# Two-layer hybrid of latent attention, gated linear attention and windowed pooling

A Trainium2 kernel in Tile, and a series of changes to it. Each change is traced through the code, then its result is given.

The kernel runs two layers over 768 tokens, 256 of context and 512 latent, with model width 1024. Each layer projects a normalised and modulated input, stages the projections in DRAM, runs gated linear attention, windowed pooling and eight-head latent attention, then sums three gated branches into `acc`, projects the sum and adds the residual. Many of the matrix products split each fp32 operand into a high and a low `F32R` part and take three matmuls in `mm3`, which accumulate in PSUM; the Scalar and Vector engines evacuate the results and DMAs carry them between SBUF and DRAM. Tiles come from pools in which a tag names a fixed number of slots, and a slot passes to the next tile of its tag once every access to the earlier tile has finished. Tile derives the semaphores from the order in which the code reads and writes tiles.

## The inputs

The reference program's inputs, by name, type and shape:

~~~text
x: float32 [1, 512, 1024]
c: float32 [1, 1024]
ctx: float32 [1, 256, 1024]
c_ctx: float32 [1024]
mod_w: float32 [2, 1024, 3072]
mod_b: float32 [2, 3072]
pre_norm: float32 [2, 1024]
post_norm: float32 [2, 1024]
w_in: float32 [2, 1024, 6592]
mla_q_norm: float32 [2, 256]
mla_w_uq: float32 [2, 256, 768]
mla_kv_norm: float32 [2, 128]
mla_w_ukv: float32 [2, 128, 1024]
pool_w: float32 [2, 4, 128, 128]
pool_scale: float32 [2, 512]
gla_af_w2: float32 [2, 16, 256]
gla_af_b: float32 [2, 256]
gla_ab_w2: float32 [2, 16, 256]
gla_ab_b: float32 [2, 256]
gla_norm: float32 [2, 128]
w_branch_mla: float32 [2, 512, 1024]
w_branch_pool: float32 [2, 512, 1024]
w_branch_gla: float32 [2, 512, 1024]
w_out: float32 [2, 1024, 1024]
~~~

## The kernel

This version passes the check below. Parts that the changes do not touch are left out, as marked.

~~~python
import math
from contextlib import ExitStack, nullcontext
from itertools import chain
import numpy as np
import concourse.tile as tile
from concourse import mybir
from concourse.bass import MemoryType
from concourse._compat import with_exitstack
F32 = mybir.dt.float32
F32R = mybir.dt.float32r
U32 = mybir.dt.uint32
AF = mybir.ActivationFunctionType
ALU = mybir.AluOpType
AX = mybir.AxisListType
P = 128
D = 1024
KD = 8
CTX = 256
LAT = 512
T = CTX + LAT
NT = T // P
DEPTH = 2
EPS = 1e-6
GRID_W = 64
HEADS = 8
GH = 4
ATT_SCALE = 96.0 ** -0.5
URGENT = 3000
LEVELS = (2, 4, 8, 16, 32, 64)
WINDOWS = (2, 4, 8, 16)
BLOCKS = {
# ... lines 32 to 34 left out
BLOCK_START = {}
BLOCK_COLS = []
# ... lines 37 to 40 left out
def hybrid_kernel(ctx, tc, io, out):
    nc = tc.nc
    V, S, G, PE = nc.vector, nc.scalar, nc.gpsimd, nc.tensor
    def opened(name, bufs=2, side=None, space=None):
        kw = {} if space is None else {"space": space}
        return tc.tile_pool(name=name, bufs=bufs, side=side, reuse_waits="tile", **kw)
    offs = {}
    const = ctx.enter_context(tc.tile_pool(name="const", bufs=1))
    stream = ctx.enter_context(tc.tile_pool(name="stream", bufs=4))
    stage = ctx.enter_context(tc.tile_pool(name="stage", bufs=2))
    small = ctx.enter_context(tc.tile_pool(name="small", bufs=4))
    dram = ctx.enter_context(tc.tile_pool(name="dram", bufs=1, space=MemoryType.DRAM))
    psz = ctx.enter_context(tc.tile_pool(name="psz", bufs=2, space=MemoryType.PSUM))
    pst = ctx.enter_context(tc.tile_pool(name="pst", bufs=2, space=MemoryType.PSUM))
    def act(out, in_, func=AF.Copy, **kw):
        return S.activation(out=out, in_=in_, func=func, **kw)
    def tt(out, a, b, op=ALU.mult, eng=None):
        return (eng or V).tensor_tensor(out=out, in0=a, in1=b, op=op)
    def stt(out, a, s, b, op0=ALU.mult, op1=ALU.mult):
        return V.scalar_tensor_tensor(out=out, in0=a, scalar=s, in1=b, op0=op0, op1=op1)
    def split(h, l, src, eng=None):
        act(h, src)
        tt(l, src, h.bitcast(F32), ALU.subtract, eng)
    def mm(out, lhsT, rhs, start, stop):
        PE.matmul(out=out, lhsT=lhsT, rhs=rhs, start=start, stop=stop)
    def mm3(out, lh, ll, rh, rl, start, stop):
        mm(out, lh, rh, start, False)
        mm(out, lh, rl, False, False)
        mm(out, ll, rh, False, stop)
    def rms_scale(ssq, n, width, name):
        ms = small.tile([P, n], F32, tag=f"ms{n}", name=f"ms_{name}", bufs=4 if n == 1 else 2)
        G.tensor_scalar(out=ms, in0=ssq, scalar1=1.0 / width, scalar2=EPS, op0=ALU.mult, op1=ALU.add)
        r = small.tile([P, n], F32, tag=f"r{n}", name=f"r_{name}", bufs=4 if n == 1 else 2)
        G.tensor_tensor(out=r, in0=ms, in1=mhalf[:, 0:n], op=ALU.pow)
        return r
    def load_raw(src, nk, width, name, pool=stream):
        raw = pool.tile([P, nk, width], F32, tag="raw", name=f"raw_{name}", bufs=3 if pool is stream else None)
        nc.sync.dma_start(out=raw, in_=src)
        return raw
    def urgent(key="x"):
        return tc.high_priority(offset=offs.get(key, URGENT)) if offs.get(key, URGENT) else nullcontext()
    def load_split(src, nk, width, name, pool=stream):
        raw = load_raw(src, nk, width, name, pool)
        h = pool.tile([P, nk, width], F32R, tag="wh", name=f"wh_{name}")
        l = pool.tile([P, nk, width], F32R, tag="wl", name=f"wl_{name}")
        with urgent("split"):
            split(h, l, raw)
        return h, l
    def load_block(src, width, name):
        return [load_split(src[:, 4 * i:4 * i + 4, :], 4, width, f"{name}_{i}") for i in range(2)]
    ident = const.tile([P, P], F32, name="ident")
    masks = const.tile([P, 4], F32, name="masks")
    rope = const.tile([P, LAT], F32, name="rope")
    pedge = const.tile([P, 4, 16], F32, name="pedge")
    mhalf = const.tile([P, 4], F32, name="mhalf")
    cmod = const.tile([P, KD, 2], F32, name="cmod")
    csil = const.tile([P, KD, 2], F32, name="csil")
    masks2 = const.tile([P, 2], F32, name="masks2")
# ... lines 99 to 104 left out
    csig = const.tile([P, KD, 2], F32, name="csig")
    act(csig, cmod, AF.Sigmoid)
    tt(csil, cmod, csig)
    chl = const.tile([P, KD, 4], F32R, name="chl")
    act(chl[:, :, 0:2], csil)
    tt(chl[:, :, 2:4], csil, chl[:, :, 0:2].bitcast(F32), ALU.subtract)
    sel = const.tile([4, 2], F32, name="sel")
    tt(sel, ident[0:4, 0:2], ident[0:4, 2:4], ALU.add)
    ones = const.tile([P, 1], F32, name="ones")
    G.memset(ones, 1.0)
    def modulation(l, pool=None):
        cols = const.tile([P, 24, 2], F32, tag=f"mcols{l}", name=f"mcols{l}")
        grow = dram.tile([2, D], F32, name=f"grow{l}")
        mods[l] = (cols, grow)
        modb = small.tile([P, 24], F32, tag="modb", name=f"modb{l}", bufs=1)
        nc.gpsimd.dma_start(out=modb, in_=io["mod_b"][l])
        pre = small.tile([P, KD], F32, tag="pre", name=f"pre{l}", bufs=1)
        nc.gpsimd.dma_start(out=pre, in_=io["pre_norm"][l])
        post = small.tile([P, KD], F32, tag="post", name=f"post{l}", bufs=1)
        nc.gpsimd.dma_start(out=post, in_=io["post_norm"][l])
        def columns(j, pt, streams=2):
            at = slice(2 * j, 2 * j + 2)
            dst = cols[:, at, 0:streams]
            def spread(v, c0):
                return v[:, 2 * j - c0:2 * j - c0 + 2].unsqueeze(2).to_broadcast([P, 2, streams])
            tt(dst, pt[:, :, 0:streams], spread(modb, 0), ALU.add)
            if j >= 8:
                tt(dst, dst, spread(post, 16))
                for st in range(streams):
                    nc.gpsimd.dma_start(out=grow[st].rearrange("(b p) -> p b", p=P)[:, 2 * j - 16:2 * j - 14], in_=dst[:, :, st])
            elif j >= 4:
                stt(dst, dst, 1.0, spread(pre, 8), ALU.add, ALU.mult)
        def chunk_on_pe(j):
            parts = j in (5, 6, 3, 7)
            ps = pst.tile([4 if parts else 2, 256], F32, tag="t", name=f"modps{l}_{j}")
            for half in range(2):
                raw = pool.tile([P, 4, 256], F32, tag="raw", name=f"raw_mod{l}_{j}_{half}", bufs=10)
                nc.sync.dma_start(out=raw, in_=io["mod_w"][l, j][:, 4 * half:4 * half + 4, :])
                if parts:
                    wh = pool.tile([P, 4, 256], F32R, tag="xin", name=f"mwh{l}_{j}_{half}", bufs=6)
                    wl = pool.tile([P, 4, 256], F32R, tag="xin", name=f"mwl{l}_{j}_{half}", bufs=6)
# ... lines 146 to 155 left out
            row = pool.tile([n, 256], F32, tag="modrow", name=f"modrow{l}_{j}")
            act(row, ps)
            pt = psz.tile([P, 2, 2], F32, tag="z", name=f"modt{l}_{j}")
# ... lines 159 to 161 left out
        def chunk_beside_pe(j):
            streams = 2 if j < 8 or l < DEPTH - 1 else 1
            acc = small.tile([P, 2, 256], F32, tag="macc", name=f"macc{l}_{j}", bufs=1)
# ... lines 165 to 183 left out
            pt = psz.tile([P, 2, 2], F32, tag="z", name=f"modt{l}_{j}")
# ... lines 185 to 204 left out
    def gate_rows(l, pool, streams):
        grow = mods[l][1]
        res = []
        for s in range(streams):
            pgt = pool.tile([P, D], F32, tag=f"pg{s}", name=f"pg{l}_{s}", bufs=1)
            nc.gpsimd.dma_start(out=pgt, in_=grow[s].partition_broadcast(P))
            res.append(pgt)
        return res
    def dtile(shape, name, dt=F32):
        return dram.tile(shape, dt, name=name)
    x1_d = dtile([LAT, D], "x1_d")
    def new_hT(l, pool):
        return (pool.tile([P, KD, T], F32R, name=f"hh{l}", bufs=1),
                pool.tile([P, KD, T], F32R, name=f"hl{l}", bufs=1))
    def xhat_tile(xt, xh, pool, name):
        junk = xh if xh is not xt else pool.tile([P, D], F32, tag="junk", name=f"junk_{name}", bufs=1)
        ssq = small.tile([P, 1], F32, tag="ssq", name=f"ssq_{name}")
        act(junk, xt, AF.Square, accum_out=ssq)
        r = rms_scale(ssq, 1, D, name)
        V.tensor_scalar(out=xh, in0=xt, scalar1=r, scalar2=None, op0=ALU.mult)
        return xh
    def affine_split(hT, cols, k, t0, n, st, src, pool, eng=None):
        v = pool.tile([P, 512], F32, tag="hv", name=f"hv_{k}_{t0}", bufs=2)
        (eng or V).tensor_scalar(out=v[:, :n], in0=src, scalar1=cols[:, 8 + k, st:st + 1],
                        scalar2=cols[:, k, st:st + 1], op0=ALU.mult, op1=ALU.add)
        split(hT[0][:, k, t0:t0 + n], hT[1][:, k, t0:t0 + n], v[:, :n])
    def z_A(blk, hT, with_ctx, name, psum=None, tag="z"):
        wh, wl = blk
        res = []
        for t0, n in ((CTX, LAT),) + (((0, CTX),) if with_ctx else ()):
            ps = (psum or psz).tile([P, n], F32, tag=tag, name=f"zA_{name}_{t0}")
            for k in range(KD):
                mm3(ps, wh[:, k, :], wl[:, k, :], hT[0][:, k, t0:t0 + n], hT[1][:, k, t0:t0 + n],
                    k == 0, k == KD - 1)
            res.append((ps, t0, n))
        return res
    def z_B(blk, c0, w, hT, t, name, psum=None, tag="z"):
        ps = (psum or psz).tile([P, w], F32, tag=tag, name=f"zB_{name}_{t}")
        ts = slice(t * P, t * P + P)
        kb = KD // len(blk)
        for k in range(KD):
            wh, wl = blk[k // kb]
            mm3(ps, hT[0][:, k, ts], hT[1][:, k, ts], wh[:, k % kb, c0:c0 + w], wl[:, k % kb, c0:c0 + w],
                k == 0, k == KD - 1)
        return ps
    def wblock(l, name, i):
        return load_split(io["w_in"][l, BLOCK_START[name] + i], KD, P, f"{name}{i}_{l}")
    def stage_out(parts, dst, name, scale=None):
        st = stage.tile([P, T], F32, tag="st", name=f"st_{name}")
        for ps, t0, n in parts:
            if scale is None:
                act(st[:, t0:t0 + n], ps)
            else:
                act(st[:, t0:t0 + n], ps, scale=scale)
        lo = min(p[1] for p in parts)
        nc.gpsimd.dma_start(out=dst[:, lo:T], in_=st[:, lo:T])
    def silu_out(parts, dst, name):
        st = stage.tile([P, T], F32, tag="st", name=f"st_{name}")
        for ps, t0, n in parts:
            act(st[:, t0:t0 + n], ps, AF.Sigmoid)
            tt(st[:, t0:t0 + n], ps, st[:, t0:t0 + n])
        lo = min(p[1] for p in parts)
        nc.gpsimd.dma_start(out=dst[:, lo:T], in_=st[:, lo:T])
    def sigm_out(parts, dst, name):
        st = stage.tile([P, T], F32, tag="st", name=f"st_{name}")
        for ps, t0, n in parts:
            act(st[:, t0:t0 + n], ps, AF.Sigmoid)
        lo = min(p[1] for p in parts)
        nc.gpsimd.dma_start(out=dst[:, lo:T], in_=st[:, lo:T])
    def layer(l, hT, close_hT, side, todo_mod):
        full = l < DEPTH - 1
        other = "left" if side == "right" else "right"
        lo = 0 if full else CTX
        tiles_out = list(range(NT)) if full else list(range(2, NT))
# ... lines 279 to 285 left out
        y_d = {n: dtile([4, P, T], f"y{n}{l}") for n in ("m", "p", "g")}
        def gate_block(nm, i, dst, fn):
            parts = z_A(wblock(l, nm, i), hT, full, f"{nm}{i}_{l}")
            with urgent("evac"):
                fn(parts, dst[i], f"{nm}{i}_{l}")
        def latent_rows(blk):
            pend = []
            def turn_latents(t, c0, lz):
                j0 = c0 // P
                pt = pst.tile([P, 3, P], F32, tag="t", name=f"ltp{l}_{t}")
                for j in range(j0, 3):
                    PE.transpose(out=pt[:, j, :], in_=lz[:, j * P:j * P + P], identity=ident)
                st = stage.tile([P, 3, P], F32, tag="st", name=f"st_qkv{l}_{t}")
                with urgent():
                    act(st[:, j0:], pt[:, j0:])
                nc.gpsimd.dma_start(out=lat_d[j0:3, :, t * P:t * P + P].rearrange("j p t -> p j t"), in_=st[:, j0:])
            for t in chain(tiles_out, () if full else range(2)):
# ... lines 303 to 306 left out
                lz = gl.tile([P, 384], F32, tag="lz", name=f"lz{l}_{t}", bufs=3)
                with urgent():
                    rs = []
                    for a, w in ((0, 256), (256, 128)):
                        if a < c0:
                            continue
                        ssq = small.tile([P, 1], F32, tag="ssq", name=f"lss{l}_{t}_{a}")
# ... lines 314 to 321 left out
        def rows_block(blk, w0, w, dst, c0, tiles, name):
            for t in tiles:
                ps = z_B(blk, w0, w, hT, t, name)
                st = stage.tile([P, w], F32, tag="st", name=f"st_{name}_{t}")
                with urgent():
                    act(st, ps)
                nc.gpsimd.dma_start(out=dst[t * P:t * P + P, c0:c0 + w], in_=st)
# ... lines 329 to 331 left out
        def z_gq():
            for c in range(2):
                parts = z_A(wblock(l, "gq", c), hT, full, f"gq{c}_{l}", psg, "g")
                stage_out(parts, zqk[2 * c:2 * c + 2].rearrange("a p t -> (a p) t"), f"gq{c}_{l}", scale=0.125)
        def z_gk():
            for c in range(2):
                parts = z_A(wblock(l, "gk", c), hT, True, f"gk{c}_{l}", psg, "g")
                stage_out(parts, zqk[4 + 2 * c:6 + 2 * c].rearrange("a p t -> (a p) t"), f"gk{c}_{l}")
        w2 = gl.tile([98, GH * P], F32R, tag="w2", name=f"w2_{l}", bufs=1)
        w2raw = gl.tile([98, GH, 2, 64], F32, tag="am", name=f"w2raw{l}")
        w2low = gl.tile([98, GH * P], F32R, tag="am", name=f"w2low{l}")
# ... lines 343 to 351 left out
        def forget(c):
            ts = slice(c * P, c * P + 2 * P)
            ap_ = gl.tile([P, 2, GH, P], F32, tag="e", name=f"e{l}_{c}", bufs=1)
            pres = []
            for i in range(2):
                pre = pst.tile([P, 2, 2 * P], F32, tag="t", name=f"pre{l}_{c}_{i}")
# ... lines 358 to 375 left out
        afab = gl.tile([98, T], F32R, tag="afab", name=f"afab{l}", bufs=1)
        krs = stage.tile([P, T], F32, tag="st", name=f"krs{l}")
# ... lines 378 to 387 left out
        lmask = gl.tile([P, len(LEVELS), P], U32, tag="lmask", name=f"lmask{l}", bufs=1)
# ... lines 389 to 391 left out
        sin = {c: gl.tile([P, GH, P], F32, tag="sin", name=f"sin{l}_{c}", bufs=NT) for c in range(NT)}
# ... lines 393 to 397 left out
        for i in range(2):
            up = gl.tile([P, 2 * GH, P], F32, tag=f"up{i}", name=f"up{i}_{l}", bufs=1)
            dn = gl.tile([P, 2 * GH, P], F32, tag=f"dn{i}", name=f"dn{i}_{l}", bufs=1)
            for rows, tl, hs in ((b, up, 0), (f, up, 4), (f, dn, 0), (b, dn, 4)):
                G.memset(tl[rows, hs:hs + 4, :], 0.0)
            updn.append((up, dn))
        def carry(rows, c, nxt_):
            n = nxt_[c]
            for h in range(GH):
                stt(sin[n][rows, h, :], sin[c][rows, h, :], tot_t[c][rows, h:h + 1], sin[n][rows, h, :],
                    ALU.mult, ALU.add)
        def gla_tile(c):
# ... lines 410 to 421 left out
            pfx = gl.tile([P, 512], F32, tag="pfx", name=f"pfx{l}_{c}")
            sfx = gl.tile([P, 512], F32, tag="sfx", name=f"sfx{l}_{c}")
            act(pfx, a, AF.Identity, scale=maskf, bias=maskb)
            act(sfx, a, AF.Identity, scale=maskb, bias=maskf)
            def halves(x, m):
                x = x.rearrange("p (b s) -> p b s", s=2 * m)
                return x[:, :, 0:m], x[:, :, m:2 * m]
            def qk_halves(x, m):
                x = x.rearrange("p (e h) t -> p e (h t)", e=2).rearrange("p e (b s) -> p e b s", s=2 * m)
                return x[:, :, :, 0:m], x[:, :, :, m:2 * m]
            def attend(kx, qx, name):
                ps = psg.tile([P, GH, P], F32, tag="g", name=f"lv_{name}")
                for h in range(GH):
                    mm(ps[:, h, :], kx[:, 4 + h, :], qx[:, h, :], True, True)
                return ps
            if with_out:
                kd = gl.tile([P, GH, P], F32, tag="ku", name=f"kd{l}_{c}")
                tt(kd, up[:, 4:8, :], dn[:, 4:8, :], ALU.add, eng=G)
                pqk = gl.tile([P, 2 * GH, P], F32, tag="pqk", name=f"pqk1{l}_{c}")
# ... lines 441 to 447 left out
                am = gl.tile([P, GH, P], F32, tag="am", name=f"am{l}_{c}")
# ... lines 449 to 451 left out
            for li, m in enumerate((1,) + LEVELS):
# ... lines 453 to 456 left out
                if lvl:
                    pqk = gl.tile([P, 2 * GH, P], F32, tag="pqk", name=f"pqk{m}{l}_{c}")
# ... lines 459 to 465 left out
                if m < 64:
                    nt = gl.tile([P, nb], F32, tag=f"tot{m}", name=f"tot{m}{l}_{c}")
                else:
                    nt = gl.tile([P, nb], F32, tag="totc", name=f"totc{l}_{c}", bufs=NT)
# ... lines 470 to 473 left out
                if m == 32:
                    vt = gl.tile([P, 512], F32, tag="v", name=f"v{l}_{c}", bufs=2)
                    nc.gpsimd.dma_start(out=vt, in_=v_d[ts, :])
                if m == 64:
                    pf, sf = (x.rearrange("p (h t) -> p h t", h=GH) for x in (pfx, sfx))
                    ku = gl.tile([P, GH, P], F32, tag="ku", name=f"ku{l}_{c}")
                    tt(ku[f], dn[f, 4:8, :], sf[f])
                    tt(ku[b], up[b, 4:8, :], pf[b])
                    if with_out:
                        qt = gl.tile([P, GH, P], F32, tag="qt", name=f"qt{l}_{c}", bufs=len(tiles_out))
# ... lines 484 to 490 left out
            if with_out:
                o_ps = psg.tile([P, GH, P], F32, tag="g", name=f"op{l}_{c}")
                for h in range(GH):
                    mm(o_ps[:, h, :], am[:, h, :], vt[:, h * P:h * P + P], True, True)
                o = gl.tile([P, GH, P], F32, tag="o", name=f"o{l}_{c}", bufs=len(tiles_out))
# ... lines 496 to 498 left out
            kt_ps = pst.tile([P, GH, P], F32, tag="t", name=f"ktp{l}_{c}")
            for h in range(GH):
                PE.transpose(out=kt_ps[:, h, :], in_=ku[:, h, :], identity=ident)
            kut = gl.tile([P, GH, P], F32, tag="kut", name=f"kut{l}_{c}", bufs=1)
            act(kut, kt_ps)
            yield
            u_ps = psg.tile([P, GH, P], F32, tag="g", name=f"up{l}_{c}")
# ... lines 506 to 538 left out
        gnorm = gl.tile([P, 1], F32, tag="gnorm", name=f"gnorm{l}", bufs=1)
# ... lines 540 to 544 left out
        def gla_rows(c):
            ps = psg.tile([P, GH, P], F32, tag="g", name=f"int{l}_{c}")
            for h in range(GH):
                mm(ps[:, h, :], qt_t[c][:, h, :], sin[c][:, h, :], True, True)
            o = o_t[c]
            tt(o, ps, o, ALU.add)
            sq = gl.tile([P, GH, P], F32, tag="ku", name=f"osq{l}_{c}")
            act(sq, o, AF.Square)
            ssq = small.tile([P, GH], F32, tag="ssq4", name=f"ossq{l}_{c}", bufs=2)
            V.tensor_reduce(out=ssq, in_=sq, axis=AX.X, op=ALU.add)
            r = rms_scale(ssq, GH, 128, f"o{l}_{c}")
            tt(o, o, r.unsqueeze(2).to_broadcast([P, GH, P]))
        def gla_out(c):
            ts = slice(c * P, c * P + P)
            ot_ps = pst.tile([P, GH, P], F32, tag="t", name=f"otp{l}_{c}")
            for h in range(GH):
                PE.transpose(out=ot_ps[:, h, :], in_=o_t[c][:, h, :], identity=ident)
            sg = gl.tile([P, GH, P], F32, tag="pfx", name=f"osg{l}_{c}")
            nc.gpsimd.dma_start(out=sg, in_=sg_d["g"][:, :, ts].rearrange("a p t -> p a t"))
            sig = gl.tile([P, GH, P], F32, tag="sfx", name=f"osig{l}_{c}")
            act(sig, sg, AF.Sigmoid)
            tt(sg, sg, sig)
            stt(sg, ot_ps, gnorm, sg)
            nc.gpsimd.dma_start(out=y_d["g"][:, :, ts].rearrange("a p t -> p a t"), in_=sg)
        order = tiles_out[::-1]
        for i, c in enumerate(order):
# ... lines 571 to 574 left out
        psc = gl.tile([P, 4], F32, tag="psc", name=f"psc{l}", bufs=1)
        nc.gpsimd.dma_start(out=psc, in_=io["pool_scale"][l])
        pw = gl.tile([P, 4, P], F32, tag="v", name=f"pw{l}")
        nc.sync.dma_start(out=pw, in_=io["pool_w"][l])
        pwh = gl.tile([P, 4, P], F32R, tag="v", name=f"pwh{l}")
        pwl = gl.tile([P, 4, P], F32R, tag="kut", name=f"pwl{l}", bufs=1)
        split(pwh, pwl, pw)
        segs = [(16, 0, CTX), (16 + CTX + 16, CTX, LAT)] if full else [(16, CTX, LAT)]
        W = segs[-1][0] + LAT + 16
        for g, w in enumerate(WINDOWS):
            u = gl.tile([P, W], F32, tag="up0", name=f"pu{l}_{g}", bufs=1)
# ... lines 586 to 590 left out
            while step <= w:
                nx = gl.tile([P, W], F32, tag="pqk", name=f"pn{l}_{g}_{step}")
# ... lines 593 to 601 left out
            pv = gl.tile([P, T], F32, tag="dn0", name=f"pv{l}_{g}", bufs=1)
            hw = w // 2
            for s0, t0, n in segs:
                stt(pv[:, t0:t0 + n], cur[:, s0:s0 + n], 1.0 / w, u[:, s0:s0 + n], ALU.mult, ALU.subtract)
                for e0, en, po in ((0, hw, 0), (n - hw, hw, 8)):
                    ed = gl.tile([P, 8], F32, tag="ped", name=f"ped{l}_{g}_{t0}_{e0}")
                    tt(ed[:, :en], cur[:, s0 + e0:s0 + e0 + en], pedge[:, g, po:po + en])
                    tt(pv[:, t0 + e0:t0 + e0 + en], ed[:, :en], u[:, s0 + e0:s0 + e0 + en], ALU.subtract)
            pvh = gl.tile([P, T], F32R, tag="up1", name=f"pvh{l}_{g}", bufs=1)
            pvl = gl.tile([P, T], F32R, tag="dn1", name=f"pvl{l}_{g}", bufs=1)
            split(pvh[:, lo:T], pvl[:, lo:T], pv[:, lo:T])
            sg = gl.tile([P, T], F32, tag="afab", name=f"psg{l}_{g}", bufs=1)
            nc.gpsimd.dma_start(out=sg[:, lo:T], in_=sg_d["p"][g][:, lo:T])
            sig = gl.tile([P, T], F32, tag="pqk", name=f"psig{l}_{g}")
            act(sig[:, lo:T], sg[:, lo:T], AF.Sigmoid)
            tt(sg[:, lo:T], sg[:, lo:T], sig[:, lo:T])
            for t0, n in ((CTX, LAT),) + (((0, CTX),) if full else ()):
                ps = psg.tile([P, n], F32, tag="g", name=f"pps{l}_{g}_{t0}")
                mm3(ps, pwh[:, g], pwl[:, g], pvh[:, t0:t0 + n], pvl[:, t0:t0 + n], True, True)
                stt(sg[:, t0:t0 + n], ps, psc[:, g:g + 1], sg[:, t0:t0 + n])
            nc.gpsimd.dma_start(out=y_d["p"][g][:, lo:T], in_=sg[:, lo:T])
        g1.close()
        g2 = ExitStack()
        ap = g2.enter_context(opened(f"att{l}", 2, side))
        pss = g2.enter_context(opened(f"pss{l}", 1, None, MemoryType.PSUM))
        psu = g2.enter_context(opened(f"psu{l}", 2, None, MemoryType.PSUM))
        qn = ap.tile([P, 2], F32, tag="qn", name=f"qn{l}", bufs=1)
        kn = ap.tile([P, 1], F32, tag="kn", name=f"kn{l}", bufs=1)
        nc.gpsimd.dma_start(out=qn, in_=io["mla_q_norm"][l])
        nc.gpsimd.dma_start(out=kn, in_=io["mla_kv_norm"][l])
        qlh = ap.tile([P, 2, T], F32R, tag="qlh", name=f"qlh{l}", bufs=1)
        qll = ap.tile([P, 2, T], F32R, tag="qll", name=f"qll{l}", bufs=1)
        klh = ap.tile([P, 1, T], F32R, tag="klh", name=f"klh{l}", bufs=1)
        kll = ap.tile([P, 1, T], F32R, tag="kll", name=f"kll{l}", bufs=1)
        for (hh, ll, gain), rows, t0 in (((klh, kll, kn), slice(2, 3), 0), ((qlh, qll, qn), slice(0, 2), lo)):
            for j, row in enumerate(range(rows.start, rows.stop)):
                src = ap.tile([P, T], F32, tag="pe", name=f"lat{l}_{row}", bufs=3)
                nc.gpsimd.dma_start(out=src[:, t0:T], in_=lat_d[row][:, t0:T])
                act(hh[:, j, t0:T], src[:, t0:T], AF.Identity, scale=gain[:, j:j + 1])
                stt(ll[:, j, t0:T], src[:, t0:T], gain[:, j:j + 1], hh[:, j, t0:T].bitcast(F32), ALU.mult, ALU.subtract)
        krr = ap.tile([P, T], F32, tag="qf", name=f"krr{l}", bufs=1)
        nc.gpsimd.dma_start(out=krr[64:128], in_=kr_d)
        krot = ap.tile([P, LAT], F32, tag="rt", name=f"krot{l}", bufs=1)
        R, R2 = slice(64, 96), slice(96, 128)
        tt(krot[R], krr[R2, CTX:T], rope[R2])
        tt(krr[R, CTX:T], krr[R, CTX:T], rope[R])
        tt(krr[R, CTX:T], krr[R, CTX:T], krot[R], ALU.add)
        krl = ap.tile([P, T], F32, tag="ypair", name=f"krl{l}", bufs=1)
        kth = [ap.tile([96, T], F32R, tag=f"kth{i}", name=f"kth{i}_{l}", bufs=1) for i in range(2)]
        ktl = [ap.tile([96, T], F32R, tag=f"ktl{i}", name=f"ktl{i}_{l}", bufs=1) for i in range(2)]
        act(kth[0][R], krr[R])
        tt(krl[R], krr[R], kth[0][R].bitcast(F32), ALU.subtract)
        act(kth[1][R], krr[R])
        for i in range(2):
            act(ktl[i][R], krl[R])
        groups = [(2, NT), (4, NT)] + ([(0, 2)] if full else [])
        def values(half):
            wvh, wvl = load_split(io["w_v"][l, half], 1, 256, f"wv{l}_{half}", ap)
            vv = ap.tile([P, NT, 4, 2, 64], F32R, tag="vv", name=f"vv{l}_{half}", bufs=1)
            for t in range(NT):
                ps = pst.tile([P, 4, 64], F32, tag="t", name=f"vps{l}_{half}_{t}")
                ts = slice(t * P, t * P + P)
                mm3(ps.rearrange("p h d -> p (h d)"), klh[:, 0, ts], kll[:, 0, ts], wvh[:, 0], wvl[:, 0], True, True)
                act(vv[:, t, :, 0, :], ps)
                tt(vv[:, t, :, 1, :], ps, vv[:, t, :, 0, :].bitcast(F32), ALU.subtract)
            return vv
        def queries_keys(head):
            kh_, kl_ = kth[head % 2], ktl[head % 2]
            wkh, wkl = load_split(io["w_k"][l, head], 1, 64, f"wk{l}_{head}", ap)
            for t0, n in ((CTX, LAT), (0, CTX)):
                ps = pst.tile([64, n], F32, tag="t", name=f"kps{l}_{head}_{t0}")
                mm3(ps, wkh[:, 0], wkl[:, 0], klh[:, 0, t0:t0 + n], kll[:, 0, t0:t0 + n], True, True)
                act(kh_[0:64, t0:t0 + n], ps)
                tt(kl_[0:64, t0:t0 + n], ps, kh_[0:64, t0:t0 + n].bitcast(F32), ALU.subtract)
            wqh, wql = load_split(io["w_uq"][l, head], 2, P, f"wq{l}_{head}", ap)
            qf = ap.tile([96, T], F32, tag="qf", name=f"qf{l}_{head}", bufs=1)
            for t0, n in ((CTX, LAT),) + (((0, CTX),) if full else ()):
                ps = pst.tile([P, n], F32, tag="t", name=f"qps{l}_{head}_{t0}")
                for kc in range(2):
                    mm3(ps, wqh[:, kc], wql[:, kc], qlh[:, kc, t0:t0 + n], qll[:, kc, t0:t0 + n],
                        kc == 0, kc == 1)
                if t0 == 0:
                    act(qf[:, 0:CTX], ps[0:96], scale=ATT_SCALE)
                    continue
                act(qf[0:64, t0:T], ps[0:64], scale=ATT_SCALE)
                rt = ap.tile([P, LAT], F32, tag="rt", name=f"rt{l}_{head}", bufs=1)
                stt(rt[R], ps[R2], ATT_SCALE, rope[R2])
                stt(qf[R, t0:T], ps[R], ATT_SCALE, rope[R])
                tt(qf[R, t0:T], qf[R, t0:T], rt[R], ALU.add)
            qh_ = ap.tile([96, T], F32R, tag="qth", name=f"qth{l}_{head}")
            ql_ = ap.tile([96, T], F32R, tag="qtl", name=f"qtl{l}_{head}")
            split(qh_[:, lo:T], ql_[:, lo:T], qf[:, lo:T])
            return kh_, kl_, qh_, ql_
        def softmax_rows(u):
# ... lines 696 to 700 left out
            ps = pss.tile([P, T], F32, tag="s", name=f"sc{nm}")
# ... lines 702 to 705 left out
            mx = small.tile([P, 1], F32, tag="mx", name=f"mx{nm}")
            V.tensor_reduce(out=mx, in_=ps[:, 0:nkey], axis=AX.X, op=ALU.max, negate=True)
            pe = ap.tile([P, T], F32, tag="pe", name=f"pe{nm}", bufs=3)
            sm = small.tile([P, 1], F32, tag="sm", name=f"sm{nm}")
            act(pe[:, 0:nkey], ps[:, 0:nkey], AF.Exp, bias=mx, accum_out=sm)
            rs = small.tile([P, 1], F32, tag="rs", name=f"rs{nm}")
# ... lines 712 to 717 left out
        def turn(u, pe):
            head, q0, nk, qi = u
            if qi == 0:
                pt_h[head, q0] = (ap.tile([P, NT, 256], F32R, tag="pth", name=f"pth{l}_{head}_{q0}"),
                                  ap.tile([P, NT, 256], F32R, tag="ptl", name=f"ptl{l}_{head}_{q0}"))
            pth, ptl = pt_h[head, q0]
            for k0 in range(0, nk, 4):
                n4 = min(4, nk - k0)
                pt = psu.tile([P, 4, P], F32, tag="u", name=f"pt{l}_{head}_{q0}_{qi}_{k0}")
# ... lines 727 to 732 left out
        def weighted_sum(head, q0, nk):
# ... lines 734 to 736 left out
            av = pst.tile([P, 256], F32, tag="t", name=f"av{l}_{head}_{q0}")
# ... lines 738 to 741 left out
            if (head, q0) == (head, groups[0][0]) and j == 0:
                yps[head // 2] = ap.tile([P, T], F32, tag="ypair", name=f"ypair{l}_{head // 2}", bufs=1)
            ypair = yps[head // 2]
            rows = slice(64 * j, 64 * j + 64)
            oth = slice(64 - 64 * j, 128 - 64 * j)
            ys = ap.tile([P, 256], F32, tag="ys", name=f"ys{l}_{head}_{q0}")
            act(ys[rows], av[oth])
            tt(ypair[rows, q0 * P:q0 * P + 256], av[rows], ys[rows], ALU.add)
            if j == 1 and q0 == groups[-1][0]:
                pair = head // 2
                sg = ap.tile([P, T], F32, tag="qf", name=f"sgm{l}_{pair}", bufs=1)
                nc.gpsimd.dma_start(out=sg[:, lo:T], in_=sg_d["m"][pair][:, lo:T])
                tt(ypair[:, lo:T], ypair[:, lo:T], sg[:, lo:T])
                if full or pair < 3:
                    nc.gpsimd.dma_start(out=y_d["m"][pair][:, lo:T], in_=ypair[:, lo:T])
        qk, pt_h, vvs, yps, rows_ = {}, {}, {}, {}, {}
        units = [(head, q0, nk, qi) for head in range(HEADS) for q0, nk in groups for qi in range(2)]
        qk[0] = queries_keys(0)
        vvs[0] = values(0)
        AHEAD = 3
# ... lines 762 to 775 left out
        weighted_sum(*units[-1][:3])
        n_mod = 0
        offs.update(split=0, evac=0, br=0)
        early_gates = ("m1",) if full else ("m1", "m2", "m0")
        for nm in ("m1", "m2", "m0"):
            for i in range(8):
                gate_block(nm, i, sm_d[nm], sigm_out if nm in early_gates else stage_out)
                if full and n_mod >= 6 and n_mod % 6 != 3:
                    next(todo_mod, None)
                n_mod += 1
        for _ in range(1 if full else 0):
            next(todo_mod, None)
        close_hT()
# ... lines 789 to 791 left out
        acc = [mp.tile([P, n_t], F32, tag="acc", name=f"acc{l}_{i}", bufs=KD) for i in range(KD)]
        def split_y(y, src):
            with urgent():
                for t in ((CTX - lo, n_t), (0, CTX - lo)):
                    if t[1]:
                        split(y[:, 0, t[0]:t[1]], y[:, 1, t[0]:t[1]], src[:, t[0]:t[1]], V if full else G)
            return y
        def load_y(yn, cc, pool, bufs):
            yr = stream.tile([P, n_t], F32, tag="raw", name=f"yr{yn}{l}_{cc}", bufs=3)
            nc.sync.dma_start(out=yr, in_=y_d[yn][cc][:, lo:T])
            return split_y(pool.tile([P, 2, n_t], F32R, tag="y", name=f"y{yn}{l}_{cc}", bufs=bufs), yr)
        def branch(yn, zn, ys, i, wb, psum, tag, sgp, done, ccs=range(4)):
            if isinstance(sgp, list):
                sgt = sgp[i // 2][:, i % 2]
            else:
                sgt = sgp.tile([P, n_t], F32, tag="st", name=f"mgt{l}_{yn}_{i}", bufs=None if sgp is stage else 2)
                nc.gpsimd.dma_start(out=sgt, in_=sm_d[zn][i][:, lo:T])
            if zn not in early_gates:
                act(sgt, sgt, AF.Sigmoid)
            c = i % 2
            wh, wl = (w if isinstance(w, dict) else [w[:, cc] for cc in range(4)] for w in wb)
            for t0, n in ((CTX, LAT),) + (((0, CTX),) if full else ()):
                ps = psum.tile([P, n], F32, tag=tag, name=f"br{l}_{yn}_{i}_{t0}")
                for cc in ccs:
                    y = ys[cc]
                    at = slice(c * P, c * P + P)
                    mm3(ps, wh[cc][:, at], wl[cc][:, at],
                        y[:, 0, t0 - lo:t0 - lo + n], y[:, 1, t0 - lo:t0 - lo + n], cc == ccs[0], cc == ccs[-1])
                with urgent("br"):
                    args = i, slice(t0, t0 + n), ps, sgt[:, t0 - lo:t0 - lo + n]
                    done(*args) if len(ccs) != 3 else done(*args, keep=True)
        def load_wb(yn, db):
            return load_split(io[f"w_branch_{yn}"][l, db], 4, 256, f"wb{yn}{l}_{db}")
        def first(i, ts, ps, sgt):
            tt(acc[i][:, ts.start - lo:ts.stop - lo], ps, sgt)
        def further(i, ts, ps, sgt, keep=False):
            at = slice(ts.start - lo, ts.stop - lo)
            gated = sgt
            if keep:
                gated = stage.tile([P, n_t], F32, tag="st", name=f"gated{l}_{i}")
            tt(gated, ps, sgt)
            tt(acc[i][:, at], acc[i][:, at], gated, ALU.add, G if (i % 2 and i < 7) and not full else V)
        def last(i, ts, ps, sgt):
            further(i, ts, ps, sgt)
            a = acc[i][:, ts.start - lo:ts.stop - lo]
            act(mh[:, i, ts], a)
            tt(ml[:, i, ts], a, mh[:, i, ts].bitcast(F32), ALU.subtract, G if not full and i in (0, 2, 4, 6) else V)
        branches = (("p", "m1", first, range(4)), ("g", "m2", further, range(4)),
# ... lines 840 to 842 left out
        for yn, zn, done, ccs in branches[:n_early]:
            wbs = {0: load_wb(yn, 0)}
            ys = [load_y(yn, cc, mp, y_bufs) for cc in ccs]
            if len(ccs) == 3:
                y_last = mp.tile([P, 2, n_t], F32R, tag="y", name=f"ym{l}_3", bufs=y_bufs)
                late_gates = []
                for i in range(0, KD, 2):
                    sgt = mp.tile([P, 2, n_t], F32, tag="y", name=f"mgt{l}_late_{i}", bufs=y_bufs)
# ... lines 851 to 864 left out
        mh = mhl.tile([P, KD, T], F32R, tag="mh", name=f"mh{l}")
        ml = mhl.tile([P, KD, T], F32R, tag="ml", name=f"ml{l}")
# ... lines 867 to 889 left out
        part = op.tile([P, NT, 512], F32, tag="part", name=f"part{l}", bufs=1)
# ... lines 891 to 897 left out
        ssqs = small.tile([P, NT, 2], F32, tag="ssq_out", name=f"ssq_out{l}", bufs=1)
        for t in order:
            junk = op.tile([P, D], F32, tag="xo", name=f"junk{l}_{t}")
# ... lines 901 to 904 left out
        for t in order:
            ps = psw.tile([P, 512], F32, tag="w", name=f"wo2_{l}_{t}")
# ... lines 907 to 912 left out
            xt = op.tile([P, D], F32, tag="xres", name=f"xres{l}_{t}", bufs=4)
            src = io["ctx"][t * P:t * P + P] if t < 2 else (io["x"] if l == 0 else x1_d)[(t - 2) * P:(t - 1) * P]
            nc.gpsimd.dma_start(out=xt, in_=src)
            xo = op.tile([P, D], F32, tag="xo", name=f"xo{l}_{t}")
            act(xo[:, 512:], ps, AF.Square, scale=D ** -0.5, accum_out=ssqs[:, t, 1:2])
            tt(xo[:, 512:], ps, pgr[1 if t < 2 else 0][:, 512:])
            ms = small.tile([P, 1], F32, tag="ms1", name=f"ms_post{l}_{t}")
            stt(ms, ssqs[:, t, 0:1], EPS, ssqs[:, t, 1:2], ALU.add, ALU.add)
            r = small.tile([P, 1], F32, tag="r1", name=f"r_post{l}_{t}")
            tt(r, ms, mhalf[:, 0:1], ALU.pow, G)
            stt(xo[:, 0:512], part[:, t, :], r, xt[:, 0:512], ALU.mult, ALU.add)
            stt(xo[:, 512:], xo[:, 512:], r, xt[:, 512:], ALU.mult, ALU.add)
            if not full:
                nc.sync.dma_start(out=out[(t - 2) * P:(t - 1) * P], in_=xo)
# ... lines 927 to 935 left out
    def emit_hT(hT, cols, xhs, t0, nt, pool):
        st = 1 if t0 < 2 else 0
        n = nt * P
        for k in range(KD):
            ps = pst.tile([P, n], F32, tag="t", name=f"xT_{t0}_{k}")
# ... lines 941 to 943 left out
            v = pool.tile([P, n], F32, tag="hv", name=f"hv_{k}_{t0}", bufs=4)
# ... lines 945 to 955 left out
    for t in (2, 3, 4, 5, 0, 1):
        xt = sp.tile([P, D], F32, tag="xin", name=f"xin{t}", bufs=6)
        nc.scalar.dma_start(out=xt, in_=io["ctx"][t * P:t * P + P] if t < 2 else io["x"][(t - 2) * P:(t - 1) * P])
        xin[t] = xt
    xT = sp.tile([P, KD, T], F32, tag="xT", name="xT0", bufs=1)
    def hT_of(k):
        for t0, n, st in ((CTX, LAT, 0), (0, CTX, 1)):
            affine_split(hT, mods[0][0], k, t0, n, st, xT[:, k, t0:t0 + n], sp, V if k >= 6 else G)
    next(mod0)
    next(mod0)
    for t in (2, 3, 4, 5, 0, 1):
        xh = xhat_tile(xin[t], xin[t], sp, f"x0_{t}")
        for hf in range(2):
            ps = psx.tile([P, 4, P], F32, tag="x", name=f"xT0_{t}_{hf}")
# ... lines 970 to 1019 left out
def _layout(inp):
    a = {k: np.asarray(v) for k, v in inp.items()}
    d = dict(_tables())
    def kblocks(w, n):
        dp, kk, nn = w.shape
        return w.reshape(dp, kk // P, P, nn // n, n).transpose(0, 3, 2, 1, 4)
    def cols(v):
        return v.reshape(v.shape[0], -1, P).transpose(0, 2, 1)
# ... lines 1028 to 1041 left out
    d["w_qkv"] = w[:, :, 0:384].reshape(DEPTH, 4, 2, P, 384).transpose(0, 1, 3, 2, 4)
    uq = a["mla_w_uq"].reshape(DEPTH, 256, HEADS, 96)
    uq = np.concatenate([uq, uq[..., 64 + rot]], axis=-1).reshape(DEPTH, 256, HEADS * P)
    d["w_uq"] = kblocks(uq, P)
    ukv = a["mla_w_ukv"].reshape(DEPTH, P, HEADS, P)
    d["w_k"] = kblocks(ukv[..., :64].reshape(DEPTH, P, 512), 64)
    d["w_v"] = kblocks(ukv[..., 64:].reshape(DEPTH, P, 512), 256)
    d["mla_q_norm"] = cols(a["mla_q_norm"])
    d["mla_kv_norm"] = cols(a["mla_kv_norm"])
# ... lines 1051 to 1063 left out
def build(arrays):
    import concourse.bacc as bacc
    nc = bacc.Bacc("TRN2", target_bir_lowering=False, num_devices=1)
    io = {k[3:]: nc.dram_tensor(k, v.shape, mybir.dt.from_np(v.dtype), kind="ExternalInput").ap()
          for k, v in arrays.items()}
    out = nc.dram_tensor("out", (LAT, D), F32, kind="ExternalOutput").ap()
    with tile.TileContext(nc, schedule_with_timeline_sim=True) as tc:
        hybrid_kernel(tc, io, out)
    return nc
def kernel(**inputs):
    from concourse.bass_utils import run_bass_kernel_spmd
    arrays = _layout(inputs)
    nc = build(arrays)
    r = run_bass_kernel_spmd(nc, [arrays], core_ids=[0])
    return r.results[0]["out"].reshape(1, LAT, D)
~~~

## The check

Each version is built for the chip and then run in the instruction-level simulator with its race detector on. The run must end, and the outputs must be finite and agree with the reference within bounds. A version can fail by a data race (a PSUM bank conflict among them), a semaphore race, a deadlock, NaN or inf, wrong values, a read of memory that it has not written, or a refusal by the build. The simulator fills memory that was never written with NaN and refuses most reads of bytes that still belong to an earlier tile. Tile gives a tile its slot at its first write; tiles of one tag take their slots in the order in which the code first writes them, while other ready work may be reordered; a deadlock over slots is found when the kernel is built.

## Change 1, to the kernel above

~~~diff
--- before.py
+++ after.py
@@ -639,20 +639,21 @@
                 nc.gpsimd.dma_start(out=src[:, t0:T], in_=lat_d[row][:, t0:T])
                 act(hh[:, j, t0:T], src[:, t0:T], AF.Identity, scale=gain[:, j:j + 1])
                 stt(ll[:, j, t0:T], src[:, t0:T], gain[:, j:j + 1], hh[:, j, t0:T].bitcast(F32), ALU.mult, ALU.subtract)
-        krr = ap.tile([P, T], F32, tag="qf", name=f"krr{l}", bufs=1)
+        krr = ap.tile([P, T], F32, tag="pe", name=f"krr{l}", bufs=3)
         nc.gpsimd.dma_start(out=krr[64:128], in_=kr_d)
-        krot = ap.tile([P, LAT], F32, tag="rt", name=f"krot{l}", bufs=1)
+        krot = ap.tile([P, LAT], F32, tag="pe", name=f"krot{l}", bufs=3)
         R, R2 = slice(64, 96), slice(96, 128)
         tt(krot[R], krr[R2, CTX:T], rope[R2])
         tt(krr[R, CTX:T], krr[R, CTX:T], rope[R])
         tt(krr[R, CTX:T], krr[R, CTX:T], krot[R], ALU.add)
         krl = ap.tile([P, T], F32, tag="ypair", name=f"krl{l}", bufs=1)
-        kth = [ap.tile([96, T], F32R, tag=f"kth{i}", name=f"kth{i}_{l}", bufs=1) for i in range(2)]
-        ktl = [ap.tile([96, T], F32R, tag=f"ktl{i}", name=f"ktl{i}_{l}", bufs=1) for i in range(2)]
+        kth = [ap.tile([96, T], F32R, tag=f"kth{i}", name=f"kth{i}_{l}", bufs=1) for i in range(3)]
+        ktl = [ap.tile([96, T], F32R, tag=f"ktl{i}", name=f"ktl{i}_{l}", bufs=1) for i in range(3)]
         act(kth[0][R], krr[R])
         tt(krl[R], krr[R], kth[0][R].bitcast(F32), ALU.subtract)
-        act(kth[1][R], krr[R])
-        for i in range(2):
+        for i in (1, 2):
+            act(kth[i][R], krr[R])
+        for i in range(3):
             act(ktl[i][R], krl[R])
         groups = [(2, NT), (4, NT)] + ([(0, 2)] if full else [])
         def values(half):
@@ -665,16 +666,22 @@
                 act(vv[:, t, :, 0, :], ps)
                 tt(vv[:, t, :, 1, :], ps, vv[:, t, :, 0, :].bitcast(F32), ALU.subtract)
             return vv
+        def keys(pair):
+            wkh, wkl = load_split(io["w_k"][l, pair], 1, P, f"wk{l}_{pair}", ap)
+            for t0, n in ((CTX, LAT), (0, CTX)):
+                ps = pst.tile([P, n], F32, tag="t", name=f"kps{l}_{pair}_{t0}")
+                mm3(ps, wkh[:, 0], wkl[:, 0], klh[:, 0, t0:t0 + n], kll[:, 0, t0:t0 + n], True, True)
+                for j in range(2):
+                    kh_, kl_ = kth[(2 * pair + j) % 3], ktl[(2 * pair + j) % 3]
+                    rows = ps[64 * j:64 * j + 64]
+                    act(kh_[0:64, t0:t0 + n], rows)
+                    tt(kl_[0:64, t0:t0 + n], rows, kh_[0:64, t0:t0 + n].bitcast(F32), ALU.subtract)
         def queries_keys(head):
-            kh_, kl_ = kth[head % 2], ktl[head % 2]
-            wkh, wkl = load_split(io["w_k"][l, head], 1, 64, f"wk{l}_{head}", ap)
-            for t0, n in ((CTX, LAT), (0, CTX)):
-                ps = pst.tile([64, n], F32, tag="t", name=f"kps{l}_{head}_{t0}")
-                mm3(ps, wkh[:, 0], wkl[:, 0], klh[:, 0, t0:t0 + n], kll[:, 0, t0:t0 + n], True, True)
-                act(kh_[0:64, t0:t0 + n], ps)
-                tt(kl_[0:64, t0:t0 + n], ps, kh_[0:64, t0:t0 + n].bitcast(F32), ALU.subtract)
+            if head % 2 == 0:
+                keys(head // 2)
+            kh_, kl_ = kth[head % 3], ktl[head % 3]
             wqh, wql = load_split(io["w_uq"][l, head], 2, P, f"wq{l}_{head}", ap)
-            qf = ap.tile([96, T], F32, tag="qf", name=f"qf{l}_{head}", bufs=1)
+            qf = stage.tile([96, T], F32, tag="st", name=f"qf{l}_{head}")
             for t0, n in ((CTX, LAT),) + (((0, CTX),) if full else ()):
                 ps = pst.tile([P, n], F32, tag="t", name=f"qps{l}_{head}_{t0}")
                 for kc in range(2):
@@ -684,7 +691,7 @@
                     act(qf[:, 0:CTX], ps[0:96], scale=ATT_SCALE)
                     continue
                 act(qf[0:64, t0:T], ps[0:64], scale=ATT_SCALE)
-                rt = ap.tile([P, LAT], F32, tag="rt", name=f"rt{l}_{head}", bufs=1)
+                rt = stage.tile([P, LAT], F32, tag="st", name=f"rt{l}_{head}")
                 stt(rt[R], ps[R2], ATT_SCALE, rope[R2])
                 stt(qf[R, t0:T], ps[R], ATT_SCALE, rope[R])
                 tt(qf[R, t0:T], qf[R, t0:T], rt[R], ALU.add)
@@ -744,12 +751,12 @@
             ypair = yps[head // 2]
             rows = slice(64 * j, 64 * j + 64)
             oth = slice(64 - 64 * j, 128 - 64 * j)
-            ys = ap.tile([P, 256], F32, tag="ys", name=f"ys{l}_{head}_{q0}")
+            ys = ap.tile([P, 256], F32, tag="ys", name=f"ys{l}_{head}_{q0}", bufs=1)
             act(ys[rows], av[oth])
             tt(ypair[rows, q0 * P:q0 * P + 256], av[rows], ys[rows], ALU.add)
             if j == 1 and q0 == groups[-1][0]:
                 pair = head // 2
-                sg = ap.tile([P, T], F32, tag="qf", name=f"sgm{l}_{pair}", bufs=1)
+                sg = stage.tile([P, T], F32, tag="st", name=f"sgm{l}_{pair}")
                 nc.gpsimd.dma_start(out=sg[:, lo:T], in_=sg_d["m"][pair][:, lo:T])
                 tt(ypair[:, lo:T], ypair[:, lo:T], sg[:, lo:T])
                 if full or pair < 3:
@@ -1044,7 +1051,7 @@
     uq = np.concatenate([uq, uq[..., 64 + rot]], axis=-1).reshape(DEPTH, 256, HEADS * P)
     d["w_uq"] = kblocks(uq, P)
     ukv = a["mla_w_ukv"].reshape(DEPTH, P, HEADS, P)
-    d["w_k"] = kblocks(ukv[..., :64].reshape(DEPTH, P, 512), 64)
+    d["w_k"] = kblocks(ukv[..., :64].reshape(DEPTH, P, 512), P)
     d["w_v"] = kblocks(ukv[..., 64:].reshape(DEPTH, P, 512), 256)
     d["mla_q_norm"] = cols(a["mla_q_norm"])
     d["mla_kv_norm"] = cols(a["mla_kv_norm"])
~~~

The change computes keys for two heads per matmul in a new `keys`, rotates `kth` and `ktl` over three buffers, and moves `krr` and `krot` to tag `pe` and `qf`, `rt` and `sg` to `stage`. Two things are to be checked: whether `keys` overwrites a `kth`/`ktl` buffer only after its previous head's scores have read it, and whether two `st` slots serve `qf`, `rt` and `sg`.

In the kernel above, which passes, `queries_keys(head)` rewrites `kth[head % 2]`, the buffer of head − 2, so that head's scores precede the call in code order. The diff leaves the calls where they are. `keys(pair)` runs inside the call for head 2·pair and writes buffers `(2 * pair + j) % 3`. Pair 1 writes 2 (unused) and 0 (head 0); pair 2 writes 1 and 2 (heads 1 and 2); pair 3 writes 0 and 1 (heads 3 and 4). Each old owner is at least two heads behind, and the buffer of the head just before is left alone, so Tile orders every overwrite after its readers.

`stage` has two slots. `qf` and `rt` take both; `tt` reads `rt` and `split` reads `qf` before `queries_keys` returns. `sg` is filled and read inside `weighted_sum`, so no third tile is needed. In the attention pool, two more key tiles add 6144 bytes per partition; `qf`, `rt` and one `ys` slot remove 3072 + 2048 + 1024. Its size is unchanged.

Verdict: it passes the check.

Result: the version passed the check.

## Change 2, to the kernel above

~~~diff
--- before.py
+++ after.py
@@ -61,6 +61,10 @@
     def split(h, l, src, eng=None):
         act(h, src)
         tt(l, src, h.bitcast(F32), ALU.subtract, eng)
+    def half_tanh(out, in_):
+        return act(out, in_, AF.Tanh, scale=0.5)
+    def gated(out, t, x):
+        return stt(out, t, 1.0, x, ALU.add, ALU.mult)
     def mm(out, lhsT, rhs, start, stop):
         PE.matmul(out=out, lhsT=lhsT, rhs=rhs, start=start, stop=stop)
     def mm3(out, lh, ll, rh, rl, start, stop):
@@ -103,7 +107,8 @@
     nc.gpsimd.dma_start(out=masks2, in_=io["masks2"])
     G.memset(mhalf, -0.5)
     csig = const.tile([P, KD, 2], F32, name="csig")
-    act(csig, cmod, AF.Sigmoid)
+    act(csig, cmod, AF.Tanh, scale=0.5)
+    V.tensor_scalar(out=csig, in0=csig, scalar1=0.5, scalar2=0.5, op0=ALU.mult, op1=ALU.add)
     tt(csil, cmod, csig)
     chl = const.tile([P, KD, 4], F32R, name="chl")
     act(chl[:, :, 0:2], csil)
@@ -261,14 +266,14 @@
     def silu_out(parts, dst, name):
         st = stage.tile([P, T], F32, tag="st", name=f"st_{name}")
         for ps, t0, n in parts:
-            act(st[:, t0:t0 + n], ps, AF.Sigmoid)
-            tt(st[:, t0:t0 + n], ps, st[:, t0:t0 + n])
+            half_tanh(st[:, t0:t0 + n], ps)
+            gated(st[:, t0:t0 + n], st[:, t0:t0 + n], ps)
         lo = min(p[1] for p in parts)
         nc.gpsimd.dma_start(out=dst[:, lo:T], in_=st[:, lo:T])
-    def sigm_out(parts, dst, name):
+    def tanh_out(parts, dst, name):
         st = stage.tile([P, T], F32, tag="st", name=f"st_{name}")
         for ps, t0, n in parts:
-            act(st[:, t0:t0 + n], ps, AF.Sigmoid)
+            half_tanh(st[:, t0:t0 + n], ps)
         lo = min(p[1] for p in parts)
         nc.gpsimd.dma_start(out=dst[:, lo:T], in_=st[:, lo:T])
     def layer(l, hT, close_hT, side, todo_mod):
@@ -562,8 +567,8 @@
             sg = gl.tile([P, GH, P], F32, tag="pfx", name=f"osg{l}_{c}")
             nc.gpsimd.dma_start(out=sg, in_=sg_d["g"][:, :, ts].rearrange("a p t -> p a t"))
             sig = gl.tile([P, GH, P], F32, tag="sfx", name=f"osig{l}_{c}")
-            act(sig, sg, AF.Sigmoid)
-            tt(sg, sg, sig)
+            half_tanh(sig, sg)
+            gated(sg, sig, sg)
             stt(sg, ot_ps, gnorm, sg)
             nc.gpsimd.dma_start(out=y_d["g"][:, :, ts].rearrange("a p t -> p a t"), in_=sg)
         order = tiles_out[::-1]
@@ -613,8 +618,8 @@
             sg = gl.tile([P, T], F32, tag="afab", name=f"psg{l}_{g}", bufs=1)
             nc.gpsimd.dma_start(out=sg[:, lo:T], in_=sg_d["p"][g][:, lo:T])
             sig = gl.tile([P, T], F32, tag="pqk", name=f"psig{l}_{g}")
-            act(sig[:, lo:T], sg[:, lo:T], AF.Sigmoid)
-            tt(sg[:, lo:T], sg[:, lo:T], sig[:, lo:T])
+            half_tanh(sig[:, lo:T], sg[:, lo:T])
+            gated(sg[:, lo:T], sig[:, lo:T], sg[:, lo:T])
             for t0, n in ((CTX, LAT),) + (((0, CTX),) if full else ()):
                 ps = psg.tile([P, n], F32, tag="g", name=f"pps{l}_{g}_{t0}")
                 mm3(ps, pwh[:, g], pwl[:, g], pvh[:, t0:t0 + n], pvl[:, t0:t0 + n], True, True)
@@ -779,7 +784,7 @@
         early_gates = ("m1",) if full else ("m1", "m2", "m0")
         for nm in ("m1", "m2", "m0"):
             for i in range(8):
-                gate_block(nm, i, sm_d[nm], sigm_out if nm in early_gates else stage_out)
+                gate_block(nm, i, sm_d[nm], tanh_out if nm in early_gates else stage_out)
                 if full and n_mod >= 6 and n_mod % 6 != 3:
                     next(todo_mod, None)
                 n_mod += 1
@@ -807,7 +812,7 @@
                 sgt = sgp.tile([P, n_t], F32, tag="st", name=f"mgt{l}_{yn}_{i}", bufs=None if sgp is stage else 2)
                 nc.gpsimd.dma_start(out=sgt, in_=sm_d[zn][i][:, lo:T])
             if zn not in early_gates:
-                act(sgt, sgt, AF.Sigmoid)
+                half_tanh(sgt, sgt)
             c = i % 2
             wh, wl = (w if isinstance(w, dict) else [w[:, cc] for cc in range(4)] for w in wb)
             for t0, n in ((CTX, LAT),) + (((0, CTX),) if full else ()):
@@ -823,14 +828,14 @@
         def load_wb(yn, db):
             return load_split(io[f"w_branch_{yn}"][l, db], 4, 256, f"wb{yn}{l}_{db}")
         def first(i, ts, ps, sgt):
-            tt(acc[i][:, ts.start - lo:ts.stop - lo], ps, sgt)
+            gated(acc[i][:, ts.start - lo:ts.stop - lo], sgt, ps)
         def further(i, ts, ps, sgt, keep=False):
             at = slice(ts.start - lo, ts.stop - lo)
-            gated = sgt
+            prod = sgt
             if keep:
-                gated = stage.tile([P, n_t], F32, tag="st", name=f"gated{l}_{i}")
-            tt(gated, ps, sgt)
-            tt(acc[i][:, at], acc[i][:, at], gated, ALU.add, G if (i % 2 and i < 7) and not full else V)
+                prod = stage.tile([P, n_t], F32, tag="st", name=f"gated{l}_{i}")
+            gated(prod, sgt, ps)
+            tt(acc[i][:, at], acc[i][:, at], prod, ALU.add, G if (i % 2 and i < 7) and not full else V)
         def last(i, ts, ps, sgt):
             further(i, ts, ps, sgt)
             a = acc[i][:, ts.start - lo:ts.stop - lo]
@@ -917,7 +922,7 @@
             act(xo[:, 512:], ps, AF.Square, scale=D ** -0.5, accum_out=ssqs[:, t, 1:2])
             tt(xo[:, 512:], ps, pgr[1 if t < 2 else 0][:, 512:])
             ms = small.tile([P, 1], F32, tag="ms1", name=f"ms_post{l}_{t}")
-            stt(ms, ssqs[:, t, 0:1], EPS, ssqs[:, t, 1:2], ALU.add, ALU.add)
+            stt(ms, ssqs[:, t, 0:1], 16 * EPS, ssqs[:, t, 1:2], ALU.add, ALU.add)
             r = small.tile([P, 1], F32, tag="r1", name=f"r_post{l}_{t}")
             tt(r, ms, mhalf[:, 0:1], ALU.pow, G)
             stt(xo[:, 0:512], part[:, t, :], r, xt[:, 0:512], ALU.mult, ALU.add)
~~~

The change replaces each shown sigmoid gate by a half-argument tanh combined through `gated`, leaves out the factor 0.5 except in `csig`, and uses `16 * EPS` in the final normalisation. Two things are to be checked: whether every branch summed into `acc` carries the same constant factor that `16 * EPS` assumes, and whether each stored gate is activated exactly once between its projection and its use in `gated`.

With t = tanh(x/2), `gated` computes (t + 1)·x, which is 2·x·sigmoid(x). `gla_out` and the pool loop apply it once to a loaded `sg`; `weighted_sum` multiplies `sg_d["m"]` in without an activation, because `silu_out` applies it before the store. Every `y_d` therefore carries 2. `first`, `further` and `last` use `gated` on the branch sum and carry another 2, so all of `acc` carries 4. The output projection is linear, so its squares carry 16, and `16 * EPS` makes `ms` exactly 16 times larger. The power −0.5 gives a quarter of the old `r`, which cancels the 4 in `part` and `xo`.

`gate_block` takes `tanh_out` for `nm in early_gates` and `stage_out` otherwise; `branch` applies `half_tanh` only for `zn not in early_gates`. The tests are complementary, so each gate is activated once. With `keep=True` the product goes to a `stage` tile and `sgt` survives for the later call. The local is now `prod`, so `gated` names the helper.

Verdict: it passes the check.

Result: the version passed the check.

## Change 3, on top of change 1

~~~diff
--- before.py
+++ after.py
@@ -28,6 +28,7 @@
 URGENT = 3000
 LEVELS = (2, 4, 8, 16, 32, 64)
 WINDOWS = (2, 4, 8, 16)
+ROT = [*range(8, 16), *range(0, 8), *range(24, 32), *range(16, 24)]
 BLOCKS = {
     "gk": (2208, 2), "gq": (1952, 2), "gg": (3008, 4), "mg": (416, 4), "px": (928, 4), "pg": (1440, 4),
     "m0": (3520, 8), "m1": (4544, 8), "m2": (5568, 8),
@@ -81,8 +82,9 @@
         return tc.high_priority(offset=offs.get(key, URGENT)) if offs.get(key, URGENT) else nullcontext()
     def load_split(src, nk, width, name, pool=stream):
         raw = load_raw(src, nk, width, name, pool)
-        h = pool.tile([P, nk, width], F32R, tag="wh", name=f"wh_{name}")
-        l = pool.tile([P, nk, width], F32R, tag="wl", name=f"wl_{name}")
+        bufs = 3 if pool is stream else None
+        h = pool.tile([P, nk, width], F32R, tag="wh", name=f"wh_{name}", bufs=bufs)
+        l = pool.tile([P, nk, width], F32R, tag="wl", name=f"wl_{name}", bufs=bufs)
         with urgent("split"):
             split(h, l, raw)
         return h, l
~~~

The change adds a constant `ROT` and gives the `wh` and `wl` tiles that `load_split` takes from `stream` three slots each instead of the pool's four. Two things are to be checked: whether the pieces of `blk` that `z_B` needs together across the tiles of `latent_rows` fit in those slots, and whether the weights loaded ahead in `wbs` for `branch` fit in them.

`_layout` shapes `w_qkv` as four pieces per layer, each with two of the eight k chunks. With four pieces in `blk`, `kb = KD // len(blk)` is 2 and `z_B` reads piece `k // kb`, so one token tile needs pieces 0 to 3, and `latent_rows` goes over six token tiles with the same pieces. Each piece is one `wh` tile from `stream`, where three slots now exist. Pieces 0, 1 and 2 take them, and the `act(h, src)` of piece 3 waits.

In layer 0 the first token tile runs k = 0 to 5 and stops at k = 6, which reads piece 3; its sum in `psz` is unfinished and cannot be evacuated. The second tile takes the other `z` slot and stops at the same k. The third needs a `z` slot. Pieces 0 to 2 are released only after the sixth tile reads them, the third tile waits for the first two, and those wait for piece 3, which waits for a `wh` slot. The circle is closed.

`load_wb` takes one slot of each tag per `db`, but layer 0 never gets as far as `wbs`.

Verdict: it deadlocks.

Result: the version deadlocked.

~~~text
DeadlockException: Deadlock detected!
Tile modb1_6691 (needed by I-6692, InstDMACopy from kernel.py::122) is waiting for a slot of tag 'modb' of pool 'small' (bufs=1); all of that tag's slots are held by modb0_125.
Tile post1_6695 (needed by I-6696, InstDMACopy from kernel.py::126) is waiting for a slot of tag 'post' of pool 'small' (bufs=1); all of that tag's slots are held by post0_129.
Tile osg0_3_3519 (needed by I-3520, InstDMACopy from kernel.py::565) is waiting for a slot of tag 'pfx' of pool 'gla0' (bufs=2); all of that tag's slots are held by osg0_4_3492, osg0_5_3465.
Tile wh_qkv3_0_2868 (needed by I-2870, InstActivation from kernel.py::57) is waiting for a slot of tag 'wh' of pool 'stream' (bufs=3); all of that tag's slots are held by wh_qkv0_0_2850, wh_qkv1_0_2856, wh_qkv2_0_2862.
[cut]
~~~

## Change 4, to the kernel above

~~~diff
--- before.py
+++ after.py
@@ -744,7 +744,7 @@
             ypair = yps[head // 2]
             rows = slice(64 * j, 64 * j + 64)
             oth = slice(64 - 64 * j, 128 - 64 * j)
-            ys = ap.tile([P, 256], F32, tag="ys", name=f"ys{l}_{head}_{q0}")
+            ys = ap.tile([P, 256], F32, tag="ys", name=f"ys{l}_{head}_{q0}", bufs=1)
             act(ys[rows], av[oth])
             tt(ypair[rows, q0 * P:q0 * P + 256], av[rows], ys[rows], ALU.add)
             if j == 1 and q0 == groups[-1][0]:
~~~

The change gives the tag `ys` in the attention pool one slot instead of two, so successive `weighted_sum` calls share one buffer. Two things are to be checked: whether each `act` into `ys` waits for the previous `tt` into `ypair` to have read it, and whether that `tt` and the release of `av` in `pst` can complete without any later `ys` write.

`ys` has two accesses in `weighted_sum`: `act(ys[rows], av[oth])` writes it and `tt(ypair[rows, q0 * P:q0 * P + 256], av[rows], ys[rows], ALU.add)` reads the same rows. A tile gets its slot at its first write, and the slot is released when all accessors of the earlier tile are done. With one slot, the `act` of the next call therefore waits for the `tt` of this one, and no half-read buffer is overwritten. The rows outside `rows` are neither written nor read.

The `tt` needs `av`, which the matmuls before it fill, the `ys` just written, and a place in `ypair`. The single `ypair` slot comes free through the previous pair's multiply by `sg` and its store to `y_d["m"]`, or for the first pair through the copies from `krl` into `ktl`. All of these stand earlier in the code, and none writes a later `ys`. The `act` and the `tt` read `av` in the same call, so its `pst` slot follows. The chain always moves forward; the smaller tag only takes 1024 bytes per partition from the pool.

Verdict: it passes the check.

Result: the version passed the check.

## Change 5, to the kernel above

~~~diff
--- before.py
+++ after.py
@@ -639,9 +639,9 @@
                 nc.gpsimd.dma_start(out=src[:, t0:T], in_=lat_d[row][:, t0:T])
                 act(hh[:, j, t0:T], src[:, t0:T], AF.Identity, scale=gain[:, j:j + 1])
                 stt(ll[:, j, t0:T], src[:, t0:T], gain[:, j:j + 1], hh[:, j, t0:T].bitcast(F32), ALU.mult, ALU.subtract)
-        krr = ap.tile([P, T], F32, tag="qf", name=f"krr{l}", bufs=1)
+        krr = ap.tile([P, T], F32, tag="pe", name=f"krr{l}", bufs=3)
         nc.gpsimd.dma_start(out=krr[64:128], in_=kr_d)
-        krot = ap.tile([P, LAT], F32, tag="rt", name=f"krot{l}", bufs=1)
+        krot = ap.tile([P, LAT], F32, tag="pe", name=f"krot{l}", bufs=3)
         R, R2 = slice(64, 96), slice(96, 128)
         tt(krot[R], krr[R2, CTX:T], rope[R2])
         tt(krr[R, CTX:T], krr[R, CTX:T], rope[R])
~~~

The change moves `krr` and `krot` from the single-slot tags `qf` and `rt` to the three-slot tag `pe`, shared with the latent `src` tiles and the softmax rows. Two things are to be checked: whether `krr` and `krot` can hold `pe` slots together once the `src` tiles are read, and whether `krr` keeps its slot until `kth` and `krl` have been written from it.

Three `src` tiles with tag `pe` are first written before `krr`: row 2 for the keys, then rows 0 and 1 for the queries. Each is read by one `act` and one `stt` in its own loop trip, and by nothing later. `krr` is the fourth tile of the tag and takes a slot once one `src` has been read; `krot` is the fifth and takes one once two have been read. Together with the remaining `src` they fill three slots, and none of these reads waits for `krr` or `krot`. All printed uses of the tag state `bufs=3`, and a slot of `T` columns, 3072 bytes, holds the 2048 bytes of `krot`.

After the three `tt`s that rotate it, `krr` is read by `act(kth[0][R], krr[R])`, by the `tt` into `krl` and by `act(kth[1][R], krr[R])`. Its release depends on all three, so a softmax row, whose `pe` is written later in the code, cannot take the slot first. The DMA fills rows 64 to 127, which cover `R` and `R2`, so every value read has been written.

Verdict: it passes the check.

Result: the version passed the check.

## Change 6, to the kernel above

~~~diff
--- before.py
+++ after.py
@@ -749,7 +749,7 @@
             tt(ypair[rows, q0 * P:q0 * P + 256], av[rows], ys[rows], ALU.add)
             if j == 1 and q0 == groups[-1][0]:
                 pair = head // 2
-                sg = ap.tile([P, T], F32, tag="qf", name=f"sgm{l}_{pair}", bufs=1)
+                sg = stage.tile([P, T], F32, tag="st", name=f"sgm{l}_{pair}")
                 nc.gpsimd.dma_start(out=sg[:, lo:T], in_=sg_d["m"][pair][:, lo:T])
                 tt(ypair[:, lo:T], ypair[:, lo:T], sg[:, lo:T])
                 if full or pair < 3:
~~~

The change takes the gate tile `sg` in `weighted_sum` from `stage` under tag `st` instead of from the attention pool under tag `qf`. Two things are to be checked: whether an `st` slot becomes free for `sg` without waiting on work that itself needs `sg`, and whether the multiply into `ypair` reads only the columns `lo:T` that the DMA from `sg_d` has filled.

`stage` has `bufs=2`, and the functions that use `st` for evacuation, such as `stage_out` and `silu_out`, fill their tile and hand it to a DMA before they return. `sg` follows the same form: a DMA fills it and one `tt` into `ypair` reads it. Tiles of one tag are first written in code order, so `sg` waits only for `st` tiles that stand before it, and their readers stand before it too. The later `gate_block` tiles wait for `sg`, while the `tt` that releases it needs only the loaded gate and `ypair` sums made earlier. No wait points forward.

The DMA writes `sg[:, lo:T]`, and the multiply reads `sg[:, lo:T]` and `ypair[:, lo:T]`. With `lo` equal to 256, `groups` writes `ypair` columns 256 to 511 and 512 to 767; with `lo` equal to 0 the group `(0, 2)` adds 0 to 255. The branch runs at `j == 1` and the last group, when both heads' 64 rows are complete. Every column read has been filled, and the tile's 3072 bytes fit an `st` slot.

Verdict: it passes the check.

Result: the version passed the check.
